# A change to a kernel

A Trainium2 kernel in raw Bass. Each change is traced through the code before it is run; then its result is given, and at the end why.

## The inputs

From the reference program:

~~~python
D_MODEL = 1024
BATCH = 1
SEQ = 256
DEPTH = 2
CTX_LEN = 256
GRID_W = 64
N_MIXERS = 2
N_HEADS = 16
N_KV_HEADS = 4
HEAD_DIM = D_MODEL // N_HEADS
KV_GROUP = N_HEADS // N_KV_HEADS
ROPE_PAIRS_PER_AXIS = HEAD_DIM // 4
ROPE_THETA = 10000.0
Q_BLOCK = 128
CONV_WIDTH = 31
CONV_PAD = CONV_WIDTH // 2
D_FF = (((8 * D_MODEL + 2) // 3 + 255) // 256) * 256
N_CONV_LAYERS = (DEPTH + N_MIXERS - 1) // N_MIXERS
N_ATTN_LAYERS = DEPTH // N_MIXERS
N_MOD = 6
EPS = 1e-6
HEAD_DIM_2 = 64
ROPE_DIMS = HEAD_DIM_2 // 4
ROPE_THETA_2 = 500000.0
CONV_W = 3
CONV_WIDTH_2 = 512
DIFF_HEADS = 4
DIFF_V_DIM = 2 * HEAD_DIM_2
NSA_HEADS = 8
NSA_GROUPS = 2
NSA_HPG = NSA_HEADS // NSA_GROUPS
CMP_BLOCK = 32
CMP_STRIDE = 16
SEL_BLOCK = 64
SEL_TOPK = 16
N_LOCAL_SEL = 2
WINDOW = 512
PHI_HIDDEN = 128
BRANCH_WIDTH = 512
N_BRANCHES = 3
D_FF_2 = 2816
ALPHA = (2 * DEPTH) ** 0.25
BETA = (8 * DEPTH) ** -0.25
LN_EPS = 1e-5
NEG = -1e30
BIG = 1e30
D_IN = sum(COL_SIZES)
def setup_inputs(seed=0):
    out = dict(first_inputs(seed))
    for name, value in second_inputs(seed + 1).items():
        if name != "x":
            out[name + "_2"] = value
    return out
def setup_inputs(seed=0):
    import zlib
    import numpy as np
    out = dict(_drawn_inputs(seed))
    spreads = {}
    factors = {'conv_b_pw1': 8.0,
     'conv_b_dw': 7.356,
     'conv_ln_b': 8.0,
     'conv_b_pw2': 6.771,
     'attn_q_g': 8.0,
     'attn_k_g': 8.0,
     'diff_subln_2': 8.0,
     'nsa_cmp_pos_2': 7.119,
     'ffn_conv_b_2': 6.073}
    for name, (base, spread) in spreads.items():
        noise = np.random.default_rng([zlib.crc32(name.encode()), seed]).standard_normal(out[name].shape)
        drawn = base * np.exp(spread * noise) if base else spread * noise
        out[name] = __import__('jax').numpy.asarray(drawn.astype(out[name].dtype))
    for name, factor in factors.items():
        out[name] = (out[name] * factor).astype(out[name].dtype)
    return out
~~~

## The kernel

This version passes the check below. Parts that the changes do not touch are left out, as marked.

~~~python
import numpy as np
from contextlib import ExitStack
import concourse.bass as bass
from concourse import mybir
F32 = mybir.dt.float32
F32R = mybir.dt.float32r
ACT = mybir.ActivationFunctionType
ALU = mybir.AluOpType
AX = mybir.AxisListType.X
D = 1024
T = 256
FT = 22
PIECE = 1024
NRAW = 7
# ... lines 15 to 22 left out
CONVW = 31
PAD = 15
CONV_DVE = (0, 1, 2, 3, 4, 5)
CONV_PE = (6, 7)
CONV_ORDER = (0, 1, 2, 3, 6, 7, 4, 5)
CHUNK = 8
CHUNKS = [(i, min(CHUNK, CONVW - i)) for i in range(0, CONVW, CHUNK)]
# ... lines 30 to 32 left out
MOD_S = [(0, 0), (0, 1), (0, 2), (0, 3)]
MOD_C = [(0, 4), (0, 5), (0, 6), (0, 7), (0, 8)]
MOD_N = [(0, 9), (1, 1)]
MOD_F = [(0, 10), (0, 11), (1, 0)]
MOD_A = [(1, 2), (1, 3)]
MOD_T = [(1, 4), (1, 5), (1, 6), (1, 7), (1, 8), (1, 9)]
MOD_G = [(1, 10), (1, 11)]
# ... lines 40 to 42 left out
def stream_blocks():
# ... lines 44 to 53 left out
    def mod(groups):
# ... lines 55 to 99 left out
def stream_plan():
    out, at = [], 0
    for blk in stream_blocks():
        width = blk[6]
        assert at % PIECE + width <= PIECE
        out.append((at, blk))
# ... lines 106 to 108 left out
def vec_plan():
    off, at = {}, 0
    for name, n in (("c", 8), ("c_ctx", 8), ("b_mod", 96), ("norm_g", 64), ("conv_b_pw1", 16), ("conv_w_dw", 248),
                    ("conv_b_dw", 8), ("conv_ln_g", 8), ("conv_ln_b", 8), ("conv_b_pw2", 8), ("attn_q_g", 1),
                    ("attn_k_g", 1), ("conv_a_w_2", 24), ("diff_lambda_2", 8), ("diff_subln_2", 2),
                    ("nsa_cmp_pos_2", 64), ("ln1_g_2", 16), ("ln1_b_2", 16), ("ln2_g_2", 16), ("ln2_b_2", 16),
                    ("ffn_conv_w_2", 264), ("ffn_conv_b_2", 88), ("nsa_phi_w2_2", 512)):
# ... lines 116 to 122 stand in the diff
    off, at = {}, 0
    for name, n in CONSTS:
        off[name] = at
        at += n
    return off, at
class Events:
# ... lines 129 to 133 left out
    def sig(self, name, *points):
        if name not in self.sems:
            self.sems[name] = self.make(name)
        self.value[name] = self.value.get(name, 0) + 1
        for p in points:
            assert not self.final or self.point[p] == (name, self.value[name]), p
            assert self.final or p not in self.point, p
            self.point[p] = (name, self.value[name])
        return self.sems[name]
    def on(self, *point):
        if not self.final:
            return None, 0
        name, v = self.point[point]
        return self.sems[name], v
# ... lines 148 to 152 left out
    def wait_ge(self, s, v):
        if s is not None and v > self.got.get(id(s), 0):
            self.e.wait_ge(s, v)
            self.got[id(s)] = v
# ... lines 157 to 162 left out
class Slots:
    def __init__(self, ev):
        self.ev, self.bufs, self.turn, self.held, self.until, self.before = ev, {}, {}, {}, {}, {}
    def place(self, stage, name, kind, ids, aps):
        self.bufs[stage, name] = (kind, ids, aps)
        self.turn[stage, name] = 0
# ... lines 169 to 183 left out
    def at(self, key):
        if key not in self.until:
            return next(iter(self.until.values()))[1]
        return self.until[key][1]
def build(nc, wstream, vecs_d, const_d, xin, out):
# ... lines 189 to 201 left out
    with ctx:
        def sb(name, shape, dt=F32):
            return ctx.enter_context(nc.sbuf_tensor(name, shape, dt))
        raw = sb("raw", [128, NRAW, PIECE])
        whi = sb("whi", [128, NPIECE, PIECE], F32R)
        wlo = sb("wlo", [128, NPIECE, PIECE], F32R)
        X = sb("X", [128, 2, 8, T])
        Hh = sb("Hh", [128, 4096], F32R)
        Hl = sb("Hl", [128, 4096], F32R)
        Y = sb("Y", [128, 4096])
        VEC = sb("VEC", [128, nvec])
        CON = sb("CON", [128, ncon])
# ... lines 214 to 221 stand in the diff
            for h in reversed(held):
                h.__exit__(None, None, None)
            return got
# ... lines 225 to 234 left out
        sig, on, now = ev.sig, ev.on, ev.now
        s_raw = [ctx.enter_context(nc.semaphore(f"raw_landed{i}")) for i in range(NRAW)]
# ... lines 237 to 239 left out
        def landed(p):
            return s_raw[p % NRAW], 16 * (p // NRAW + 1)
        slots = Slots(ev)
        slots.place(0, "pm", "bank", range(0, 5), [b[:, :] for b in banks[0:5]])
        slots.place(0, "pt", "bank", range(5, 7), [b[:, :] for b in banks[5:7]])
        slots.place(0, "pst", "bank", [7], [banks[7][:, :]])
# ... lines 246 to 252 stand in the diff
        scratch(1, row=[0, 1], sq=[2, 3], acc=[4], t=[5, 6, 7], s=[8, 9, 10])
        scratch(2, hr=[1, 2, 3, 4, 7, 8], hq=[9, 10], wide=[5, 6])
        scratch(3, row=[0], p=[7, 8, 9, 10])
        scratch(4, row=[0, 1], sq=[2, 3], acc=[4], t=[5, 6, 7], s=[8, 9, 10])
        for l in range(2):
# ... lines 258 to 262 left out
            scratch(14 + 10 * l, cv=[0, 1, 2, 3, 4])
            scratch(15 + 10 * l, acc=[5], ds=[6], sq=[0, 1, 2, 3, 4], t=[7, 8, 9, 10])
        def con(name, a=0, b=None, p0=0, p1=128):
            n = dict(CONSTS)[name]
            return CON[p0:p1, coff[name] + a:coff[name] + (n if b is None else b)]
        def vec(name, i=0, n=1):
            return VEC[:, voff[name] + i:voff[name] + i + n]
# ... lines 270 to 285 left out
        def two(ap):
            return ap.rearrange("p (s t) -> p s t", s=2)
        def gate_at(m):
# ... lines 289 to 295 stand in the diff
        cmp_v = [MOD[0:15].rearrange("p a b c -> p (a b c)")[:, 0:128],
                 MA[0:15].rearrange("p a b c d -> p (a b c d)")[:, 0:128]]
        PC = Y[0:15, 0:2048].rearrange("p (h q) -> p h q", h=8)
        lam_at = (112, 208)
        MOD_AT = {"S": MOD_S, "C": MOD_C, "N": MOD_N, "F": MOD_F, "A": MOD_A, "T": MOD_T, "G": MOD_G}
# ... lines 301 to 317 left out
        def sync(e):
            w = Seen(e)
            def load(dst, src, s):
                e.dma_start(dst, src).then_inc(s, 16)
            nv0, nc0 = voff["conv_b_pw1"], coff["ones"]
            load(VEC[:, 0:nv0], vecs_d[:, 0:nv0], s_vec)
            for p in range(npiece):
                if p >= NRAW:
                    if p - NRAW in israw:
                        w.wait_ge(*on("wdone", p - NRAW))
                    else:
                        w.wait_ge(*on("lo", p - NRAW))
# ... lines 330 to 341 left out
        def tensor(e):
            w = Seen(e)
            at = [0]
            pend, ends = [], []
            def block(kind):
                p, o, width, last, got = blocks[at[0]]
                at[0] += 1
                assert got == kind, (got, kind, at[0])
                return p, o, last
            def bank(ring, key, *until):
                for u in slots.take(0, ring, key, *until):
                    w.wait_ge(*u)
                return slots.at(key)
            def lin(keys, kt, src, n, xon, until=None):
                got = [bank("pm", ("lin",) + key, *(until(key) if until else [("ev",) + key])) for key in keys]
                for k in range(kt):
                    for ti, key in enumerate(keys):
                        p, o, last = block("w")
# ... lines 360 to 364 left out
                        dst = got[ti][:, 0:n]
# ... lines 366 to 371 left out
                        points = ([("wdone", p)] if last else []) + ([("lin",) + key] if k == kt - 1 else [])
                        if points:
                            i.then_inc(sig("pe_lin", *points), 1)
# ... lines 375 to 378 left out
            def lin_tok(key, kind, n, tiles, src, xon, until):
                got = [bank("pm", ("lin", key, s), *until(s)) for s in range(tiles)]
                for k in range(8):
                    p, o, last = block(kind)
# ... lines 383 to 389 left out
                    for s in range(tiles):
                        xa, xb = xh[:, s * 128:(s + 1) * 128], xl[:, s * 128:(s + 1) * 128]
                        e.matmul(got[s][:, 0:n], xa, hi, start=k == 0, stop=False)
                        e.matmul(got[s][:, 0:n], xb, hi, start=False, stop=False)
                        i = e.matmul(got[s][:, 0:n], xa, lo, start=False, stop=k == 7)
# ... lines 395 to 418 stand in the diff
                for l, g in ends[:n]:
                    t = slots.at(("row", l, g))
                    b = bank("pm", ("modtr", l, g), ("mod", l, g))
# ... lines 422 to 428 stand in the diff
                mean = con(mat)[:, 0:128:128 // parts]
                for c in range(n // 128):
                    i = e.matmul(b[:, c * parts:(c + 1) * parts], tile[:, c * 128:(c + 1) * 128], mean,
                                 start=start and c == 0, stop=stop and c == n // 128 - 1)
                i.then_inc(sig("pe_stat", point), 1)
            def acc_sums(S, n):
                b = bank("pst", ("stat", S), ("root", S))
# ... lines 436 to 438 left out
            def spread(S, n, until, root=None):
                b = bank("pt", ("spread", S), *until)
                col = slots.at(("root", S)) if root is None else root
                w.wait_ge(*on("rec", S))
                for c in range(n // 128):
                    i = e.matmul(b[:, c * 128:(c + 1) * 128], col[:, c:c + 1].broadcast_to((128, 128)), con("ident"),
# ... lines 445 to 448 left out
            def x_sums(R, n, every=2):
                b = bank("pst", ("stat", R), ("root", R))
                for k in range(8):
                    w.wait_ge(*on("sq", R, k))
                    sums(R, slots.at(("sq", R, k)), b, n, k == 0, k == 7, ("sums", R) if k == 7 else ("xsum", R, k))
                    if k % every == 0:
                        bite(1)
# ... lines 456 to 468 stand in the diff
            for ti, k in enumerate(CONV_PE):
                b = bank("pm", ("conv", k), ("cv", k))
                for c, (i0, n) in enumerate(CHUNKS):
                    w.wait_ge(*on("dg", k, c))
                    w.wait_ge(*on("u", k))
                    w.wait_ge(*on("pad"))
                    dg = DG[:, (ti * len(CHUNKS) + c) % 3, :, :]
                    for q in range(n):
# ... lines 477 to 483 stand in the diff
            for n, k in enumerate(CONV_ORDER):
                w.wait_ge(*on("cv", k))
                i = e.matmul(b, con("mean"), Y[:, k * 512:(k + 1) * 512], start=n == 0, stop=n == 7)
            i.then_inc(sig("pe_stat", ("sums", "cm")), 1)
            feed("N")
            b = bank("pt", ("stat", "cv"), ("root", "cv"))
# ... lines 490 to 508 stand in the diff
            def ffn(l, parts, n, S, Yk):
                src = H2 if n == 512 else H1
# ... lines 511 to 518 left out
                    singles([("down", l, pi, m) for m in range(8)], FIRST, cnt, lambda k: hid(l, k, n), n,
                            lambda k: [("hidl", l, j0 + k)])
                    j0 += cnt
# ... lines 522 to 530 stand in the diff
                b = bank("pst", ("stat", key), ("root", key))
                w.wait_ge(*on("sq", key))
                sums(key, slots.at(("sq", key)), b, n, True, True, ("sums", key), "mean64", 2)
            def head_spread(key, n):
                b = bank("pt", ("spread", key), ("scaled", key))
                wide = slots.at(("wide", key))
                w.wait_ge(*on("wide", key))
                for c in range(n // 128):
                    i = e.matmul(b[:, c * 128:(c + 1) * 128], wide[:, c * 128:(c + 1) * 128], con("ident"), start=True, stop=True)
                i.then_inc(sig("pe_stat", ("spread", key)), 1)
            def rope(key, src, rot):
                b = bank("pt", ("rot", key), ("rsin", key))
                w.wait_ge(*rest_in)
                e.matmul(b[:, 0:T], con(rot), src, start=True, stop=True).then_inc(sig("pe_rope", ("rot", key)), 1)
# ... lines 545 to 561 left out
            for j in range(2, 8):
                q_lin(j)
                if j == 2:
                    for m in range(2):
                        kr = slots.at(("hr", ("k", m)))
                        w.wait_ge(*on("roped", ("k", m)))
                        for g in range(2):
                            b = bank("pt", ("dup", m, g), ("k1l", 2 * m + g))
                            e.matmul(b, con(f"dup{g}"), kr, start=True, stop=True).then_inc(sig("pe_rope", ("dup", m, g)), 1)
                w.wait_ge(*on("scaled", ("q", j - 2)))
                rope(("q", j - 2), slots.at(("hr", ("q", j - 2)))[:, 0:T], "rot1")
# ... lines 573 to 583 stand in the diff
                h, qt = n // 2, n % 2
                o = (h % 2) * 64
                b = bank("pm", ("as", n), ("aexp", n))
# ... lines 587 to 612 left out
            for n in range(37):
# ... lines 614 to 619 left out
                if n in (8, 12):
                    l = n // 4 - 2
                    b = bank("pst", ("lamsum", l), ("lamexp", l))
# ... lines 623 to 629 stand in the diff
            mod_tr()
# ... lines 631 to 640 stand in the diff
            residual("r3", "y3", T)
            for l in range(2):
                DQ, DK, DV, NQ, KD, VD, YCh, YCl = MIX[l]
# ... lines 644 to 659 left out
                def early(i):
# ... lines 661 to 664 left out
                    elif what[0] == "hidden":
# ... lines 666 to 669 left out
                        for half in range(2):
                            p, o, last = block("raw")
                            at[0] += 7
                            w.wait_ge(*landed(p))
# ... lines 674 to 676 left out
                            i_.then_inc(sig("pe_cmp", *([("wdone", p)] + ([("hid", l, kv)] if half else []))), 1)
# ... lines 678 to 682 left out
                def early_dup(i):
                    if 0 <= i < len(EARLY) and EARLY[i][0] == "kdup":
                        br = EARLY[i][1]
                        src = slots.at(("r", l, EARLY[i]))
                        for g in range(2):
                            b = bank("pt", ("zdup", l, br, g), ("kd", l, br, g))
                            w.wait_ge(*on("zr", l, EARLY[i]))
                            e.matmul(b[:, 0:T], con(f"dup{g}"), src[:, 0:T], start=True, stop=True).then_inc(
                                sig("pe_rope", ("zdup", l, br, g)), 1)
                def hidden_tr(kv):
# ... lines 693 to 695 left out
                    e.transpose(b[:, 256:286], gl[0:30, 0:128], con("ident", 0, 30, 0, 30)).then_inc(sig("pe_cmp", ("glt", l, kv)), 1)
# ... lines 697 to 842 left out
                def centered(F, keys, kt, src, xo):
# ... lines 844 to 856 left out
                    e.matmul(s[:, 0:T], con("mean4"), slots.at(("macc", l, F))[:, 0:T], start=True, stop=True).then_inc(
# ... lines 858 to 869 left out
                    e.matmul(db[:, 0:T], con("mean"), ds[:, 0:T], start=True, stop=True).then_inc(sig("pe_stat", ("dmean", l, F)), 1)
# ... lines 871 to 885 left out
        def scalar(e):
# ... lines 887 to 889 left out
            def hi_to(key, ahead=AHEAD):
                for s in range(nxt[0], reach(key, ahead) + 1):
                    p = split_of[s]
                    w.wait_ge(*landed(p))
                    if s >= NPIECE:
                        w.wait_ge(*on("wdone", split_of[s - NPIECE]))
                    e.activation(whi[:, s % NPIECE, :], raw[:, p % NRAW, :], ACT.Copy).then_inc(sig("act_hi", ("hi", p)), 1)
# ... lines 897 to 901 left out
            def preload(func):
                w.wait_ge(*con_in)
                e.activation(SM[:, 255:256], con("eps6"), func)
            def row(stage, name, g):
# ... lines 906 to 912 stand in the diff
                w.wait_ge(*on("sums", S))
                e.activation(t[:, 0:cols], slots.at(("stat", S))[:, 0:cols], ACT.Sqrt, bias=con(eps)).then_inc(
# ... lines 915 to 926 left out
            def modulated(S, l, shift, segs, k):
                t = slots.at(("mt", S, k))
                w.wait_ge(*on("mod", l, 2 * shift))
                w.wait_ge(*on("mod", l, 2 * shift + 1))
                w.wait_ge(*on("mt", S, k))
                for s in range(segs):
                    i = e.activation(Hh[:, k * 512 + s * T:k * 512 + (s + 1) * T], t[:, s * T:(s + 1) * T], ACT.Identity,
# ... lines 934 to 940 stand in the diff
                acc_square(1, "x0", k, X[:, 0:2, k, :], two)
            row(1, "S", 0)
            row(1, "S", 1)
            root("x0", 4, ("spread", "x0"))
            preload(ACT.Sigmoid)
            row(1, "S", 2)
            row(1, "S", 3)
# ... lines 948 to 959 left out
            chunks = [(k, c) for k in CONV_PE for c in range(len(CHUNKS))]
            for j in range(8):
# ... lines 962 to 964 left out
                e.activation(t, slots.at(("lin", "pw1", 2 * j)), ACT.Sigmoid, bias=vec("conv_b_pw1", 8 + j)).then_inc(
                    sig("act_ev", ("ev", "pw1", 2 * j)), 1)
# ... lines 967 to 973 stand in the diff
                    diag(*chunks[i + 3])
                if c == len(CHUNKS) - 1:
# ... lines 976 to 982 stand in the diff
                row(1, "C", g)
                g += 1
            preload(ACT.Sqrt)
            for k in range(8):
                t = buf(1, "sq", ("sq", "cv", k), ("sums", "cv") if k == 7 else ("xsum", "cv", k))
                w.wait_ge(*on("cent", k))
                e.activation(t, Y[:, k * 512:(k + 1) * 512], ACT.Square).then_inc(sig("act_sq", ("sq", "cv", k)), 1)
            row(1, "N", 0)
            root("cv", 4, ("spread", "cv"))
            preload(ACT.Silu)
            row(1, "N", 1)
            def conv_hi(k):
                w.wait_ge(*on("csl", k))
                e.activation(H2(k)[0], slots.at(("ct", k)), ACT.Copy).then_inc(sig("act_x", ("xh", "cn", k)), 1)
            for k in range(8):
                t = slots.at(("ct", k))
                w.wait_ge(*on("ct", k))
                e.activation(t, t, ACT.Silu, bias=vec("conv_ln_b", k), scale=vec("conv_ln_g", k)).then_inc(
# ... lines 1001 to 1006 left out
            for m in range(8):
# ... lines 1008 to 1010 left out
                e.activation(y, slots.at(("lin", "pw2", m)), ACT.Identity, bias=vec("conv_b_pw2", m)).then_inc(
# ... lines 1012 to 1032 left out
            def ffn(l, parts, n, Yk, stage):
                j0 = 0
                for pi, cnt in enumerate(parts):
                    def hidden(j):
# ... lines 1037 to 1039 left out
                        e.activation(hid(l, j - j0, n)[0], slots.at(("fs", l, j))[:, 0:n], ACT.Copy).then_inc(
                            sig("act_hid", ("hidh", l, j)), 1)
                    for j in range(j0, j0 + cnt):
# ... lines 1043 to 1045 left out
                        e.activation(t[:, 0:n], slots.at(("lin", "up", l, j, 0))[:, 0:n], ACT.Silu).then_inc(
# ... lines 1047 to 1054 left out
                    for m in range(8):
                        y = Y[:, m * 512:m * 512 + n]
                        hi_to(("down", l, pi, m))
                        if pi == 0:
                            w.wait_ge(*on("lin", "down", l, pi, m))
                            e.activation(y, slots.at(("lin", "down", l, pi, m))[:, 0:n], ACT.Copy).then_inc(
# ... lines 1061 to 1080 left out
            def q_hi(j):
                w.wait_ge(*on("roped", ("q", j)))
                w.wait_ge(*on("lin", "v", 3))
                e.activation(Q1(j)[0], slots.at(("hr", ("q", j)))[:, 0:T], ACT.Copy).then_inc(sig("act_q", ("q1h", j)), 1)
# ... lines 1085 to 1090 left out
            for s in range(4):
                b3 = slots.at(("lin", "v", s))[:, 0:256].rearrange("p (g d) -> p g d", g=4)
                w.wait_ge(*on("lin", "v", s))
                e.activation(V1h[:, s, :, 0:64], b3, ACT.Copy).then_inc(sig("act_v", ("vh", s)), 1)
            for j in range(8):
                hi_to(("q", j))
                head(("q", j), T)
                if j == 2:
                    for m in range(2):
                        for g in range(2):
                            w.wait_ge(*on("dup", m, g))
                            e.activation(K1h[:, 2 * m + g, :], slots.at(("dup", m, g)), ACT.Copy).then_inc(
# ... lines 1103 to 1110 left out
            def lam_exp(l):
                o = lam_at[l]
                w.wait_ge(*on("lamsum", l))
                e.activation(SM[:, o + 4:o + 6], slots.at(("lamsum", l))[:, 0:2], ACT.Exp).then_inc(sig("act_lam", ("lamexp", l)), 1)
            for n in range(38):
# ... lines 1116 to 1121 left out
                if 0 <= n - 2 < 32:
# ... lines 1123 to 1129 left out
                    e.activation(probs(h)[0][:, :, qt * 128:(qt + 1) * 128],
                                 slots.at(("at", m)).rearrange("p (s q) -> p s q", s=4), ACT.Copy).then_inc(
                        sig("act_att", ("ph", m)), 1)
                if n >= 6 and n % 2 == 0:
# ... lines 1134 to 1136 left out
                    e.activation(Y[o:o + 64, j * T:(j + 1) * T], slots.at(("ao", h))[o:o + 64, 0:T], ACT.Copy).then_inc(
                        sig("act_o", ("ao_ev", h)), 1)
                    if h % 2:
                        w.wait_ge(*on("ao_ev", h))
                        e.activation(Q1(j)[0], Y[:, j * T:(j + 1) * T], ACT.Copy).then_inc(sig("act_o", ("oth", j)), 1)
# ... lines 1142 to 1148 left out
            for m in range(8):
# ... lines 1150 to 1154 left out
                e.activation(y, slots.at(("lin", "wo", m))[:, 0:T], ACT.Copy).then_inc(sig("act_ev", ("ev", "wo", m)), 1)
# ... lines 1156 to 1168 left out
            for k in range(8):
                w.wait_ge(*on("x", "r3", k))
                e.activation(XS(k)[0], X[:, 0, k, :], ACT.Copy).then_inc(sig("act_x", ("xph", k)), 1)
            for l in range(2):
                DQ, DK, DV, NQ, KD, VD, YCh, YCl = MIX[l]
                st = 10 + 10 * l
                def copied(key, *until):
# ... lines 1176 to 1178 left out
                    e.activation(t[:, 0:T], slots.at(("lin", "z", l, key))[:, 0:T], ACT.Copy).then_inc(
# ... lines 1180 to 1186 left out
                for s in range(2):
                    w.wait_ge(*on("lin", dvn, s))
                    e.activation(DV[:, s, :], slots.at(("lin", dvn, s)), ACT.Copy).then_inc(sig("act_ev", ("dv", l, s)), 1)
# ... lines 1190 to 1238 left out
                for n in range(12):
                    if n < 8:
                        nk = 128 * (n % 2 + 1)
                        p, sm = slots.at(("dp", l, n)), slots.at(("dsm", l, n))
                        for m in range(2):
                            w.wait_ge(*on("dneg", l, n, m))
                            pm = p[:, m * 256:m * 256 + nk]
# ... lines 1246 to 1356 left out
                def merged_hi(k):
                    w.wait_ge(*on("mgc", l, k))
                    w.wait_ge(*on("lin", "mz", l, 7))
                    e.activation(XS(k)[0], Y[:, k * T:(k + 1) * T], ACT.Copy).then_inc(sig("act_x", ("oh", l, k)), 1)
# ... lines 1361 to 1380 left out
                def centered(F, keys, then):
# ... lines 1382 to 1399 left out
                    e.activation(t[:, 0:2], t[:, 0:2], ACT.Sqrt, bias=con("eps5")).then_inc(sig("act_root", ("root", S)), 1)
                    preload(then)
                    b = "ln1_b_2" if F == 1 else "ln2_b_2"
                    for k in range(8):
                        t = slots.at(("lnt", l, F, k))
                        w.wait_ge(*on("lnt", l, F, k))
                        if l == 1 and F == 2:
                            e.activation(X[:, 0, k, :], t[:, 0:T], ACT.Identity, bias=vec(b, l * 8 + k)).then_inc(
                                sig("act_x", ("x_out", k), ("lnh", l, F, k)), 1)
                        else:
                            e.activation(XS(k)[0], t[:, 0:T], ACT.Identity, bias=vec(b, l * 8 + k)).then_inc(
# ... lines 1411 to 1413 left out
                for pi, cnt in enumerate(FFN1):
# ... lines 1415 to 1418 left out
                    def fh(j):
# ... lines 1420 to 1422 left out
                        e.activation(FH[l][0][:, j - j0, :], slots.at(("cv", l, j))[:, T:2 * T], ACT.Copy).then_inc(
                            sig("act_hid", ("fh", l, j)), 1)
                    for j in range(j0, j0 + cnt):
                        t = buf(st + 4, "cv", ("cv", l, j), ("fl", l, j))
                        for s in range(2):
# ... lines 1428 to 1431 left out
                            e.activation(t[:, s * T:(s + 1) * T], slots.at(("lin",) + key)[:, 0:T], ACT.Identity,
                                         scale=vec("ffn_conv_w_2", l * 132 + 88 + c), bias=vec("ffn_conv_b_2", l * 44 + c)).then_inc(
# ... lines 1434 to 1450 left out
        def vector(e):
            w = Seen(e)
            nxt = [0]
            def lo_to(key, ahead=AHEAD):
                for s in range(nxt[0], reach(key, ahead) + 1):
# ... lines 1456 to 1461 left out
                    e.tensor_tensor(wlo[:, i, :], raw[:, p % NRAW, :], f32(whi[:, i, :]), ALU.subtract).then_inc(
# ... lines 1463 to 1469 left out
            def step(i, *points):
                i.then_inc(sig("dve_step", *points), 1)
            def acc_add(S, k, n):
# ... lines 1473 to 1476 left out
                points = [("accadd", S, k)] + ([("acc", S)] if k == 7 else [])
                e.tensor_tensor(acc, acc, slots.at(("sq", S, k))[:, 0:n], ALU.add).then_inc(sig("dve_acc", *points), 1)
# ... lines 1479 to 1489 left out
            def mod_scale(l, slot, which, gi, plus):
                w.wait_ge(*on("mod", l, 2 * which))
                w.wait_ge(*on("mod", l, 2 * which + 1))
# ... lines 1493 to 1523 left out
            def residual(R, S, l, slot, segs, pool=True):
# ... lines 1525 to 1529 left out
                def add(k):
                    t = slots.at(("rt", R, k))
                    xs = X[:, 0:2, k, :] if segs == 2 else X[:, 0, k, :]
                    w.wait_ge(*on("rt", R, k))
# ... lines 1534 to 1537 left out
                for k in range(8):
# ... lines 1539 to 1544 left out
                    i.then_inc(sig("dve_x", ("rt", R, k), *([("rdone", R, 7)] if k == 7 else [])), 1)
# ... lines 1546 to 1570 left out
            taps = [(k, i) for pair in (CONV_DVE[c:c + 2] for c in range(0, len(CONV_DVE), 2)) for i in range(CONVW) for k in pair]
            def tap(n=1):
                for k, i in taps[:n]:
                    y = two(Y[:, k * 512:(k + 1) * 512])
                    u = U[:, k, :, i:i + T]
                    wt = vec("conv_w_dw", i * 8 + k)
                    points = [("tap", k, i)] + ([("cv", k)] if i == CONVW - 1 else [])
                    if i == 0:
                        w.wait_ge(*on("u", k))
                        c = e.tensor_scalar(y, u, wt, vec("conv_b_dw", k), ALU.mult, ALU.add)
                    else:
                        w.wait_ge(*on("tap", k, i - 1))
                        c = e.scalar_tensor_tensor(out=y, in0=u, scalar=wt, in1=y, op0=ALU.mult, op1=ALU.add)
                    c.then_inc(sig("dve_conv", *points), 1)
                del taps[:n]
            for j in range(8):
                lo_to(("pw1", 2 * j))
                if j >= 2:
                    tap(5)
# ... lines 1590 to 1592 left out
                e.scalar_tensor_tensor(out=U[:, j, :, PAD:PAD + T], in0=two(slots.at(("lin", "pw1", 2 * j + 1))),
                                       scalar=vec("conv_b_pw1", j), in1=two(t), op0=ALU.add, op1=ALU.mult).then_inc(
                    sig("dve_u", ("u", j), ("ev", "pw1", 2 * j + 1)), 1)
                lo_to(("pw1", 2 * j + 1))
                if j >= 2:
# ... lines 1598 to 1604 stand in the diff
                y = Y[:, k * 512:(k + 1) * 512]
                w.wait_ge(*on("sums", "cm"))
                e.tensor_tensor(y, y, slots.at(("stat", "cm")), ALU.subtract).then_inc(sig("dve_x", ("cent", k)), 1)
            rec("cv", 4)
# ... lines 1609 to 1612 left out
            for k in range(8):
                t = buf(1, "t", ("ct", k), ("xl", "cn", k))
                w.wait_ge(*on("spread", "cv"))
                w.wait_ge(*on("cent", k))
                e.tensor_tensor(t, Y[:, k * 512:(k + 1) * 512], slots.at(("spread", "cv")), ALU.mult).then_inc(
# ... lines 1618 to 1692 left out
            def rope(key, dst, src, cs, sn, done):
                t = buf(0, "rt", ("rt", key), done)
                w.wait_ge(*on("rot", key))
                e.tensor_tensor(t, slots.at(("rot", key))[:, 0:T], con(sn), ALU.mult).then_inc(sig("dve_rope", ("rsin", key)), 1)
                e.tensor_tensor(dst, src, con(cs), ALU.mult).then_inc(sig("dve_rope", ("rcos", key)), 1)
                w.wait_ge(*on("rcos", key))
                e.tensor_tensor(dst, dst, t, ALU.add).then_inc(sig("dve_rope", done), 1)
# ... lines 1700 to 1744 left out
            def lam_end(l):
                o = lam_at[l]
                w.wait_ge(*on("lamexp", l))
                e.tensor_tensor(SM[:, o + 6:o + 7], SM[:, o + 4:o + 5], SM[:, o + 5:o + 6], ALU.subtract).then_inc(
# ... lines 1749 to 1751 left out
                e.tensor_scalar(SM[:, o + 7:o + 8], SM[:, o + 6:o + 7], LAM_INIT[l], None, ALU.add).then_inc(
# ... lines 1753 to 1770 left out
                    e.tensor_tensor(pl, slots.at(("at", m)).rearrange("p (s q) -> p s q", s=4), f32(ph), ALU.subtract).then_inc(
                        sig("dve_att", ("pl", m)), 1)
# ... lines 1773 to 1793 left out
            for l in range(2):
# ... lines 1795 to 2021 left out
                def centered(F, keys, then):
# ... lines 2023 to 2025 left out
                    def less(m):
                        points = [("cent", l, F, m)] + ([("less4", l, F)] if m == 3 else [])
                        e.tensor_tensor(ysl(m), ysl(m), s, ALU.subtract).then_inc(sig("dve_y", *points), 1)
# ... lines 2029 to 2052 left out
                    w.wait_ge(*on("mean4", l, F))
# ... lines 2054 to 2090 left out
                    last = l == 1 and F == 2
# ... lines 2092 to 2113 left out
                for pi, cnt in enumerate(FFN1):
# ... lines 2115 to 2121 left out
                        e.tensor_tensor(FH[l][1][:, j - j0, :], slots.at(("cv", l, j))[:, T:2 * T], f32(FH[l][0][:, j - j0, :]),
                                        ALU.subtract).then_inc(sig("dve_hid", ("fl", l, j)), 1)
                    for j in range(j0, j0 + cnt):
                        t = slots.at(("cv", l, j))
                        for s in range(2):
                            key = ("up2", l, j, s)
                            bk = slots.at(("lin",) + key)
                            cv = t[:, s * T:(s + 1) * T]
# ... lines 2130 to 2132 left out
                            e.scalar_tensor_tensor(out=cv[:, 1:T], in0=bk[:, 0:T - 1], scalar=vec("ffn_conv_w_2", c + 44),
                                                   in1=cv[:, 1:T], op0=ALU.mult, op1=ALU.add).then_inc(sig("dve_hid", ("cv1", l, j, s)), 1)
                            w.wait_ge(*on("cv1", l, j, s))
                            e.scalar_tensor_tensor(out=cv[:, 2:T], in0=bk[:, 0:T - 2], scalar=vec("ffn_conv_w_2", c),
                                                   in1=cv[:, 2:T], op0=ALU.mult, op1=ALU.add).then_inc(
# ... lines 2138 to 2158 left out
        def gpsimd(e):
            w = Seen(e)
            nxt = [0]
            def lo_to(key, ahead=AHEAD):
                for s in range(nxt[0], reach(key, ahead) + 1):
# ... lines 2164 to 2169 left out
                    e.tensor_tensor(wlo[:, i, :], raw[:, p % NRAW, :], f32(whi[:, i, :]), ALU.subtract).then_inc(
                        sig("pool_lo", ("lo", p)), 1)
            def residual(R, segs):
                for k in (1, 3, 5, 7):
                    t = slots.at(("rt", R, k))
# ... lines 2175 to 2180 stand in the diff
            residual("r1", 2)
            for s in range(4):
                w.wait_ge(*on("vl", s))
# ... lines 2184 to 2196 left out
            for l in range(2):
                st = 10 + 10 * l
                lo_to(("mb", l, 7, 2), 0)
                def centered(F, keys):
# ... lines 2201 to 2217 left out
                    for k in range(8):
                        w.wait_ge(*on("lnt", l, F, k))
                        e.tensor_tensor(X[:, 0, k, :], slots.at(("lnt", l, F, k))[:, 0:T],
                                        vec(b, l * 8 + k).broadcast_to((128, T)), ALU.add).then_inc(
# ... lines 2222 to 2231 left out
        block = ctx.enter_context(nc.Block())
# ... lines 2233 to 2241 left out
        @block.gpsimd
        def _(e):
            gpsimd(e)
        @block.tensor
        def _(e):
            tensor(e)
def const_array():
    off, n = const_plan()
    c = np.zeros((128, n), np.float32)
    def put(name, a):
# ... lines 2252 to 2257 stand in the diff
    put("mean128", np.full((128, 128), 1.0 / 128))
    put("mean64", (i[:, None] // 64 == i[None, :] // 64) / 64.0)
    r1 = np.zeros((128, 128))
    for j in range(0, 128, 2):
        r1[j + 1, j] = -1
        r1[j, j + 1] = 1
    put("rot1", r1)
    r2 = np.zeros((128, 128))
    for b in (0, 64):
        for j in range(8):
            r2[b + 8 + j, b + j] = -1
# ... lines 2269 to 2290 left out
def vec_array(a):
    off, n = vec_plan()
    v = np.zeros((128, n), np.float32)
    def put(name, m):
        v[:m.shape[0], off[name]:off[name] + m.shape[1]] = m
# ... lines 2296 to 2309 left out
def stream_array(a):
    plan, total = stream_plan()
    w = np.zeros((total // PIECE, 128, PIECE), np.float32)
    for at, (kind, name, idx, r0, c0, n, width) in plan:
        dst = w[at // PIECE, :, at % PIECE:at % PIECE + n]
# ... lines 2315 to 2323 left out
def kernel(**inputs):
# ... lines 2325 to 2336 left out
    aps = [nc.dram_tensor(n, v.shape, F32, kind="ExternalInput").ap() for n, v in arrays.items()]
# ... lines 2338 to 2342 left out
~~~

## The check

Each version is built for the chip and then run in the instruction-level simulator with its race detector on. The run must end, and the outputs must be finite and agree with the reference within bounds. A version can fail by a data race, a semaphore race, a deadlock, NaN or inf, wrong values, a read of memory that it has not written, or a refusal by the build. The simulator fills memory that was never written with NaN and refuses most reads of bytes that still belong to an earlier tile.

## Change 1, to the kernel above

~~~diff
--- before.py
+++ after.py
@@ -116,7 +116,7 @@
         off[name] = at
         at += n
     return off, at
-CONSTS = (("eps6", 1), ("eps5", 1), ("ident", 128), ("mean", 128), ("ones", 128), ("mean4", 128), ("mean128", 128),
+CONSTS = (("eps6", 1), ("eps5", 1), ("pick", 2), ("ident", 128), ("mean", 128), ("ones", 128), ("mean4", 128), ("mean128", 128),
           ("mean64", 128), ("rot1", 128), ("rot2", 128), ("dup0", 128), ("dup1", 128), ("cos1", 256), ("sin1", 256),
           ("cos2", 256), ("sin2", 256), ("causal", 256), ("cmpadd", 30), ("cmpok", 30))
 def const_plan():
@@ -214,8 +214,9 @@
         MOD = sb("MOD", [128, 2, 48, 2])
         MA = sb("MA", [128, 2, 4, 2, 8])
         SM = sb("SM", [128, 256])
+        csz = sb("csz", [128, 8, 32])
         tmpb = sb("tmpb", [128, NTMP, 512])
-        rtb = sb("rtb", [128, 3, T])
+        rtb = sb("rtb", [128, 2, T])
         def overlay(*specs):
             held = [nc.sbuf_tensor(name, shape, dt) for name, shape, dt in specs]
             got = [h.__enter__() for h in held]
@@ -246,7 +247,7 @@
         slots.place(0, "root", "root", range(3), [SM[:, 218 + 8 * i:226 + 8 * i] for i in range(3)])
         slots.place(0, "small", "small", range(8), [SM[:, 16 + 12 * i:28 + 12 * i] for i in range(8)])
         slots.place(0, "dg", "dg", range(3), [DG[:, i, :, :] for i in range(3)])
-        slots.place(0, "rt", "rt", range(3), [rtb[:, i, :] for i in range(3)])
+        slots.place(0, "rt", "rt", range(2), [rtb[:, i, :] for i in range(2)])
         def scratch(stage, **rings):
             for name, ids in rings.items():
                 slots.place(stage, name, "tmp", ids, [tmpb[:, i, :] for i in ids])
@@ -289,7 +290,6 @@
             return X[:, 1, m, :] if m < 8 else Y[:, m * T:(m + 1) * T]
         def probs(h):
             return [x[:, 2048 * (h % 2):2048 * (h % 2 + 1)].rearrange("p (s q) -> p s q", s=4)[:, :, 0:T] for x in (Hh, Hl)]
-        csv = SM[:, 0:16].rearrange("p (s k) -> p k s", s=2)
         dvar = SM[:, 242:250]
         gate3 = SM[:, 128:176].rearrange("p (s c) -> p s c", s=2)
         cmp_k = SM[:, 176:206]
@@ -395,24 +395,30 @@
                         points = ([("wdone", p)] if last and s == tiles - 1 else []) + ([("lin", key, s)] if k == 7 else [])
                         if points:
                             i.then_inc(sig("pe_lin", *points), 1)
-            def mod_quarter(l, g, q):
-                if q == 0:
+            def mod_half(l, g, half):
+                if half == 0:
                     w.wait_ge(*on("sil"))
                     bank("pst" if (l, g) in MOD_T else "pm", ("mod", l, g), ("row", l, g))
                 dst = slots.at(("mod", l, g))
-                p, o, last = block("raw")
-                at[0] += 1
-                w.wait_ge(*landed(p))
-                e.matmul(dst[0:2, :], csv[:, 2 * q, :], raw[:, p % NRAW, 0:512], start=q == 0, stop=False)
-                points = [("wdone", p)] + ([("modmm", l, g)] if q == 3 else [])
-                e.matmul(dst[0:2, :], csv[:, 2 * q + 1, :], raw[:, p % NRAW, 512:1024], start=False, stop=q == 3).then_inc(
-                    sig("pe_mod", *points), 1)
+                pieces = []
+                for q in range(2):
+                    pieces.append(block("raw")[0])
+                    at[0] += 1
+                w.wait_ge(*landed(pieces[0]))
+                w.wait_ge(*landed(pieces[1]))
+                for c in range(4):
+                    p = pieces[c // 2]
+                    i = e.matmul(dst[32 * c:32 * c + 32, :], csz[:, 4 * half + c, :], raw[:, p % NRAW, (c % 2) * 512:(c % 2 + 1) * 512],
+                                 start=half == 0, stop=half == 1)
+                    if c % 2:
+                        points = [("wdone", p)] + ([("modmm", l, g)] if half and c == 3 else [])
+                        i.then_inc(sig("pe_mod", *points), 1)
             def feed(name):
-                pend.extend((l, g, q) for l, g in MOD_AT[name] for q in range(4))
+                pend.extend((l, g, half) for l, g in MOD_AT[name] for half in range(2))
             def bite(n):
-                for l, g, q in pend[:n]:
-                    mod_quarter(l, g, q)
-                    if q == 3:
+                for l, g, half in pend[:n]:
+                    mod_half(l, g, half)
+                    if half:
                         ends.append((l, g))
                 del pend[:n]
             def mod_tr(n=99):
@@ -422,7 +428,7 @@
                     w.wait_ge(*con_in)
                     w.wait_ge(*on("row", l, g))
                     for j in range(4):
-                        i = e.transpose(b[:, 2 * j:2 * j + 2], t[0:2, j * 128:(j + 1) * 128], con("ident", 0, 2, 0, 2))
+                        i = e.matmul(b[:, 2 * j:2 * j + 2], t[:, j * 128:(j + 1) * 128], con("pick"), start=True, stop=True)
                     i.then_inc(sig("pe_mod", ("modtr", l, g)), 1)
                 del ends[:n]
             def sums(key, tile, b, n, start, stop, point, mat="mean", parts=1):
@@ -456,13 +462,13 @@
             def hx(S):
                 return lambda k: [("xh", S, k), ("xl", S, k)]
             feed("S")
-            bite(8)
+            bite(4)
             acc_sums("x0", 512)
             mod_tr(1)
-            bite(4)
+            bite(2)
             spread("x0", 512, [("mt", "n0", 7)])
             mod_tr(1)
-            bite(4)
+            bite(2)
             mod_tr()
             singles([("pw1", 2 * j + s) for j in range(8) for s in range(2)], FIRST, 8, H2, 512, hx("n0"))
             feed("C")
@@ -477,7 +483,7 @@
                         i = e.matmul(two(b), dg[:, q, :], U[:, k, :, i0 + q:i0 + q + T], start=i0 + q == 0, stop=i0 + q == CONVW - 1)
                     i.then_inc(sig("pe_conv", *([("dgused", k, c)] + ([("conv", k)] if c == len(CHUNKS) - 1 else []))), 1)
                     mod_tr(1)
-                    bite(3)
+                    bite(2)
             bite(99)
             mod_tr()
             b = bank("pst", ("stat", "cm"), ("cent", 7))
@@ -490,19 +496,18 @@
             for k in range(8):
                 w.wait_ge(*on("sq", "cv", k))
                 sums("cv", slots.at(("sq", "cv", k)), b, 512, k == 0, k == 7, ("sums", "cv") if k == 7 else ("xsum", "cv", k))
-                if k % 2:
+                if k % 4 == 3:
                     bite(1)
-            bite(4)
+            bite(2)
             spread("cv", 512, [("ct", 7)])
             bite(99)
             mod_tr()
             singles([("pw2", m) for m in range(8)], FIRST, 8, H2, 512, hx("cn"))
             acc_sums("y0", 512)
             feed("F")
-            bite(2)
+            bite(1)
             residual("r0", "y0", 512)
-            x_sums("r0", 512)
-            bite(1)
+            x_sums("r0", 512, 3)
             spread("r0", 512, [("mt", "n1", 7)])
             bite(99)
             mod_tr(1)
@@ -522,9 +527,9 @@
                 acc_sums(Yk, n)
             ffn(0, FFN0, 512, "n1", "y1")
             feed("A")
-            bite(3)
+            bite(1)
             residual("r1", "y1", 512)
-            x_sums("r1", 512, 1)
+            x_sums("r1", 512, 3)
             mod_tr()
             spread("r1", 512, [("mt", "n2", 7)])
             def head_sums(key, n):
@@ -573,11 +578,11 @@
                 head_spread(("q", j - 1), T)
                 head_sums(("q", j), T)
             feed("T")
-            bite(2)
+            bite(1)
             head_spread(("q", 7), T)
             w.wait_ge(*on("scaled", ("q", 6)))
             rope(("q", 6), slots.at(("hr", ("q", 6)))[:, 0:T], "rot1")
-            bite(2)
+            bite(1)
             w.wait_ge(*on("scaled", ("q", 7)))
             rope(("q", 7), slots.at(("hr", ("q", 7)))[:, 0:T], "rot1")
             def a_scores(n):
@@ -623,7 +628,8 @@
                     w.wait_ge(*on("lamprod", l))
                     e.matmul(b[:, 0:2], con("ones"), SM[:, lam_at[l]:lam_at[l] + 2], start=True, stop=True).then_inc(
                         sig("pe_stat", ("lamsum", l)), 1)
-                bite(1)
+                if n % 2:
+                    bite(1)
                 if n % 4 == 1:
                     mod_tr(1)
             bite(99)
@@ -631,10 +637,9 @@
             singles([("wo", m) for m in range(8)], FIRST, 8, Q1, T, lambda k: [("otl", k)])
             acc_sums("y2", T)
             feed("G")
-            bite(2)
+            bite(1)
             residual("r2", "y2", T)
-            x_sums("r2", T)
-            bite(1)
+            x_sums("r2", T, 4)
             spread("r2", T, [("mt", "n3", 7)])
             bite(99)
             ffn(1, FFN1, T, "n3", "y3")
@@ -906,7 +911,7 @@
                 l, q = MOD_AT[name][g]
                 t = buf(stage, "row", ("row", l, q), ("modtr", l, q))
                 w.wait_ge(*on("modmm", l, q))
-                e.activation(t[0:2, :], slots.at(("mod", l, q))[0:2, :], ACT.Copy).then_inc(sig("act_mod", ("row", l, q)), 1)
+                e.activation(t, slots.at(("mod", l, q)), ACT.Copy).then_inc(sig("act_mod", ("row", l, q)), 1)
             def root(S, cols, until, eps="eps6"):
                 t = buf(0, "root", ("root", S), until)
                 w.wait_ge(*con_in)
@@ -934,7 +939,9 @@
                                      bias=mvec(l, shift, s, k))
                 i.then_inc(sig("act_x", ("xh", S, k)), 1)
             w.wait_ge(*vec_in)
-            e.activation(SM[:, 0:16], vec("c", 0, 16), ACT.Silu).then_inc(sig("act_mod", ("sil",)), 1)
+            w.wait_ge(*on("zero"))
+            e.activation(csz[:, :, 0:2], vec("c", 0, 16).rearrange("p (s k) -> p k s", s=2), ACT.Silu).then_inc(
+                sig("act_mod", ("sil",)), 1)
             preload(ACT.Sqrt)
             w.wait_ge(*x_in)
             for k in range(8):
@@ -967,7 +974,7 @@
                 hi_to(("pw1", 2 * j + 1))
                 if 2 <= j < 5:
                     diag(*chunks[j - 2])
-            done = [i * 3 for i in range(1, len(chunks) + 1)]
+            done = [i * 2 for i in range(1, len(chunks) + 1)]
             g = 0
             for i, (k, c) in enumerate(chunks):
                 if i + 3 < len(chunks):
@@ -976,7 +983,7 @@
                     w.wait_ge(*on("conv", k))
                     e.activation(Y[:, k * 512:(k + 1) * 512], slots.at(("conv", k)), ACT.Identity,
                                  bias=vec("conv_b_dw", k)).then_inc(sig("act_ev", ("cv", k)), 1)
-                while g < len(MOD_C) and 4 * (g + 1) <= done[i]:
+                while g < len(MOD_C) and 2 * (g + 1) <= done[i]:
                     row(1, "C", g)
                     g += 1
             while g < len(MOD_C):
@@ -1598,7 +1605,7 @@
                     tap(5)
             left = len(taps)
             for g, (l, q) in enumerate(MOD_C):
-                tap(len(taps) - left + (46, 62, 78, 104, left)[g])
+                tap(len(taps) - left + (28, 40, 52, 64, 76)[g])
                 mod_add(l, q)
             tap(len(taps))
             for k in range(8):
@@ -2175,6 +2182,7 @@
                     xs = X[:, 0:2, k, :] if segs == 2 else X[:, 0, k, :]
                     w.wait_ge(*on("rt", R, k))
                     e.tensor_tensor(xs, xs, two(t) if segs == 2 else t[:, 0:T], ALU.add).then_inc(sig("pool_x", ("x", R, k)), 1)
+            e.memset(csz[:, :, :], 0.0).then_inc(sig("pool_pad", ("zero",)), 1)
             e.memset(U[:, :, :, 0:PAD], 0.0)
             e.memset(U[:, :, :, PAD + T:], 0.0).then_inc(sig("pool_pad", ("pad",)), 1)
             residual("r0", 2)
@@ -2252,6 +2260,7 @@
         c[:, off[name]:off[name] + a.shape[1]] = a
     i = np.arange(128)
     put("ident", np.eye(128))
+    put("pick", (i[:, None] % 32 == np.arange(2)[None, :]).astype(np.float32))
     put("ones", np.ones((128, 128)))
     put("mean", np.full((128, 128), 1.0 / 1024))
     put("mean4", np.full((128, 128), 1.0 / 512))
~~~

### Trace

1. The hunks, in order.
 - `CONSTS` gains `("pick", 2)` between `eps5` and `ident`. `CON` grows by 8 bytes per partition.
 - `csz` [128, 8, 32] F32 is added (1024 bytes). `rtb` goes from 3 rows to 2 (1024 bytes less), and the "rt" ring goes from 3 slots to 2.
 - `csv`, a view of `SM[:, 0:16]`, is removed.
 - `mod_quarter` becomes `mod_half`: four 32-row matmuls into partitions 0, 32, 64 and 96 of one bank, two stream pieces per call.
 - `mod_tr`: the transposes become matmuls against `con("pick")`.
 - The `bite` counts change in S, conv, cv, r0, r1, T, the attention loop, G and r2.
 - Scalar: `row` copies 128 partitions, the Silu writes `csz`, and `done` and the row condition count halves.
 - Vector: new tap positions before `mod_add`.
 - GpSimd: a memset of `csz` signals `("zero",)` on `pool_pad`.
 - `const_array` puts `pick`.

2. Constants and space. `csz` adds 8·32·4 = 1024 bytes and `rtb` gives back 256·4 = 1024, so growth is 8 bytes. `pick` is 128 by 2, with ones where partition % 32 equals the column, and `put` uses the offset by name. `mod_tr` still has `w.wait_ge(*con_in)` before its first read. This closes.

3. Does the split keep k right? Formerly quarter q used k = 2q and 2q+1. Now half 0 gives c = 0..3, k = 0..3, from pieces 0, 0, 1, 1; half 1 gives k = 4..7. Column halves follow `c % 2`. Each piece holds two blocks, and `block("raw")` followed by `at[0] += 1` consumes both. The mapping is the old one. `wdone` goes on c = 1 and c = 3, the last read of each piece, and the Trainium skill states that matmuls complete in program order.

4. Do four groups in one bank clear each other's bits? `start=half == 0` runs once per quadrant. By the Trainium skill's PSUM page a `first_mm` clears the bank only on the quadrants it writes, and groups in different quadrants are independent. The four outputs start at 0, 32, 64 and 96, one quadrant each. Closed.

5. Who writes `csz`? GpSimd's `e.memset(csz[:, :, :], 0.0)` signals `("zero",)`; ScalarE waits for it and then writes columns 0:2; TensorE waits on `sil`. Columns 2..31 are therefore zero, and rows 2..31 of every quadrant in PSUM are written zeros. `row` copies all 128 rows, so the matmul against `pick` reads only written data and sums the four quadrants. Each of the four outputs has its own two columns and `start=True`; nothing accumulates across them. Closed.

6. "rt" with two slots: `rope` on VectorE takes one with release point `done` and writes and reads it within one call. Two slots suffice for that printed use.

7. Does A get all its halves? Two groups give 4. `bite(1)` plus `x_sums(..., 3)` at k = 0, 3, 6 gives 4, so the following `mod_tr()` finds both groups in `ends`. N: k = 3, 7 gives 2, then `bite(2)` makes 4. F: 1 + 3, and `bite(99)` takes the other 2.

8. T uses the single bank of "pst", shared with `lamsum`. T0 completes before the loop. At odd n: T1 at 1 and 3, T2 at 5 and 7, T3 at 9 and 11. `lamsum` at 8 and 12 falls between whole groups, so no open group holds the bank. Closed.

9. Conv: the bank order on "pm". It has `range(0, 5)`, five banks. `bank` calls `slots.take` and waits for what it returns. The body of `take` is left out; `turn[stage, name] = 0` and `held` show a ring with a turn per name. Each chunk does, in this order, the conv matmuls, `mod_tr(1)`, `bite(2)`. CONVW = 31 and CHUNK = 8 give 4 chunks per k. `ends` is empty after the S `mod_tr()`, and `feed("C")` stands just before.
 - k = 6: conv6 takes bank 1 of the round, to be released by `("cv", 6)`.
 - Chunk 0: `mod_tr(1)` does nothing; both halves of C0 run, taking number 2.
 - Chunk 1: `modtr` C0 takes number 3; C1 takes number 4.
 - Chunk 2: `modtr` C1 takes number 5; C2 takes number 6.
 Number 6 of a five-bank ring is conv6's bank.

10. Can `("cv", 6)` have happened by then? ScalarE posts it under `if c == len(CHUNKS) - 1:` after `w.wait_ge(*on("conv", k))`. TensorE signals `("conv", k)` only with the last matmul of chunk 3. TensorE stands in chunk 2, in the bank take of `mod_half` for C2, with chunk 3's matmuls behind it on the same queue. So TensorE waits for ScalarE's `cv` 6, and ScalarE waits for TensorE's `conv` 6: a cycle. No other engine posts either point in the printed lines.

11. Does the same count disagree with the passing code? There, `bite(3)` runs quarters.
 - Chunk 0: C0 takes number 2, three quarters done.
 - Chunk 1: no transpose yet; C0 finishes and C1 takes number 3.
 - Chunk 2: `modtr` C0 is number 4; C1 finishes and C2 is number 5.
 - Chunk 3: the conv matmuls post `("conv", 6)`, and only then does `modtr` C1 take number 6.
 Its wait on `cv` 6 is satisfiable. The old schedule fits the ring exactly, and so does its second k: conv7 is number 7, and number 12, the transpose of C4, comes in chunk 7 after `("conv", 7)`. That supports the ring reading and shows that the new pace, one whole group per chunk, moves the sixth take one chunk too early.

12. Could ScalarE's rows help? `row(1, "C", 0)` and `row(1, "C", 1)` follow chunks 0 and 1 and let `modtr` C0 and C1 proceed. They release the banks of C0 and C1, not conv6's, so only an allocator that skips an older held bank would escape. The lines of `take` that would show this are absent, but a per-ring `turn` speaks against it.

13. Remaining places: the `done` list gives 2, 4, ..., and rows at i = 0..4 match groups finished after chunk i. The tap counts 28..76 only move `mod_add` among the taps. Neither breaks the cycle.

14. Weighing: arithmetic, zero fill, quadrant accumulation and stream order hold. The one fault is the sixth "pm" take in chunk 2 of conv 6, which waits on an evacuation that needs chunk 3. It does not depend on timing. The forecast is a deadlock between TensorE and ScalarE, with the unseen body of `take` as the only doubt.

Verdict before the run: it deadlocks (chance of passing: 10 in 100).

### Result

The version deadlocked.

~~~text
DeadlockException: Deadlock detected!
simulate(): machine quiescent with 41 timeline(s) still parked — deadlock:
  core 0 I-10517: parked on SemWait { wait: SyncWait { sync_type: semaphore, id: 124, ant_name: Some("act_ev"), wait_mode: sem_ge_imm, wait_value: Some(9), wait_reg: None }, receive_overhead_ns: 12 }
  core 0 I-1389: parked on SemWait { wait: SyncWait { sync_type: semaphore, id: 112, ant_name: Some("pe_mod"), wait_mode: sem_ge_imm, wait_value: Some(34), wait_reg: None }, receive_overhead_ns: 8 }
  core 0 I-146: parked on SemWait { wait: SyncWait { sync_type: semaphore, id: 112, ant_name: Some("pe_mod"), wait_mode: sem_ge_imm, wait_value: Some(31), wait_reg: None }, receive_overhead_ns: 0 }
[cut]
~~~

## Trying a fix

Steps 9 and 10 found it: `act_ev` 9 is `("cv", 6)`, after eight pw1 evacuations. `pe_mod` 31 and 34 are C2's first `wdone` and its `modmm`; both lie behind TensorE's sixth take. The message is cut. Pace and `done` need three halves per two chunks.

~~~diff
--- before.py
+++ after.py
@@ -484,5 +484,5 @@
                     i.then_inc(sig("pe_conv", *([("dgused", k, c)] + ([("conv", k)] if c == len(CHUNKS) - 1 else []))), 1)
                     mod_tr(1)
-                    bite(2)
+                    bite(1 + c % 2)
             bite(99)
             mod_tr()
@@ -975,5 +975,5 @@
                 if 2 <= j < 5:
                     diag(*chunks[j - 2])
-            done = [i * 2 for i in range(1, len(chunks) + 1)]
+            done = [3 * i // 2 for i in range(1, len(chunks) + 1)]
             g = 0
             for i, (k, c) in enumerate(chunks):
~~~

Halves accumulate as 1, 3, 4, 6, 7, 9, 10. The sixth take becomes C2 in chunk 3, after `("conv", 6)`; the twelfth, C4's transpose, comes in chunk 7 after `("conv", 7)`. Rows follow their groups. The new tap positions only make VectorE wait. The main risk is a fault hidden until now: A1 now ends at k = 6 of the r1 sums, and the scalar order there is left out. Chance of passing: 83 in 100.

The patched version passed the check.

The patched version passed. That confirms the cycle in the conv loop, and no fault hidden behind it showed, though the version was not run on a chip.

The patch cures the fault and gives up the pace of `bite(2)`: C4 now ends in chunk 6, not 4. "Need three halves per two chunks" is too strong: one half per chunk, with `done` to match, would also keep the takes late enough. No run tested the `done` hunk alone. By the code the patched pace needs it: with the unpatched list ScalarE would wait in `row(1, "C", 2)` for C2 before it posts `("cv", 6)`, and C2's take, the sixth, waits for that point.

## Why change 1 failed

The rule comes from the code: a take waits for the previous user's release, here the evacuation of a sum still open on the same queue. Before the change, the pace of `bite(3)` in quarters kept the take that reuses the conv bank behind the last conv matmul. The waits are real semaphores, so a chip would hang too (not run); the Trainium skill's page on hangs lists unsatisfiable waits as a cause.

The trace in hindsight. Steps 9 and 10 decided it.

Step 10 is false in one link: "ScalarE waits for TensorE's `conv` 6". With 6 as the third entry of `done`, ScalarE first reaches `row(1, "C", 2)`, in its turn for chunk 2, and waits there for `modmm` of C2. The cycle stands either way.

Steps 9 and 12 rested on the left-out body of `take`. The first result settles that doubt: no bank was skipped. The counts of step 11 for the passing pace recount correctly, and the patched version keeps the same two turning points: its sixth take falls in chunk 3 and its twelfth in chunk 7.

To carry over. When a change alters how many bank takes fall inside an open accumulation, count the takes on that ring against its number of banks, from the take that opens the accumulation until the matmul that lets its bank be released. Then check that the engine that posts the release does not first wait for work behind the take that reuses the bank.
